# A change to a kernel

A Trainium2 kernel in Tile for eight cores. Each change is traced through the code before it is run; then its result is given, and at the end why.

## The inputs

From the reference program:

~~~python
D_MODEL = 1024
BATCH = 1
SEQ = 1024
DEPTH = 1
GLA_HEADS = 4
GLA_V = D_MODEL // 2
GLA_DV = GLA_V // GLA_HEADS
GLA_DK = GLA_DV // 2
GLA_QK = GLA_HEADS * GLA_DK
GLA_GATE_RANK = 16
GLA_GATE_NORMALIZER = 16.0
HGRN_HEADS = 4
HGRN_V = D_MODEL - GLA_V
HGRN_DV = HGRN_V // HGRN_HEADS
HGRN_DK = 128
HGRN_K = HGRN_HEADS * HGRN_DK
MIX_WIDTH = GLA_V + HGRN_V
CHUNK = 64
D_FF = 4 * D_MODEL
N_MOD = 6
EPS = 1e-6
IN_SPLITS = (GLA_QK, GLA_QK, GLA_V, GLA_GATE_RANK, GLA_V,
             HGRN_K, HGRN_K, HGRN_V, HGRN_V)
IN_WIDTH = sum(IN_SPLITS)
IN_OFFSETS = [int(o) for o in np.cumsum(IN_SPLITS)[:-1]]
kernel_name = "hymba_style_gla_hgrn2_adaln_layer"
_drawn_inputs = setup_float32
def setup_float32(seed: int = 0) -> dict:
    key = jax.random.key(0)
    ks = jax.random.split(key, 14)
    nrm = jax.random.normal
    f32 = jnp.float32
    return {
        "x": nrm(ks[0], (BATCH, SEQ, D_MODEL), f32),
        "c": nrm(ks[1], (BATCH, D_MODEL), f32),
        "w_ada": nrm(ks[2], (DEPTH, D_MODEL, N_MOD * D_MODEL), f32) * (D_MODEL ** -0.5),
        "b_ada": nrm(ks[3], (DEPTH, N_MOD * D_MODEL), f32) * 0.02,
        "w_in": nrm(ks[4], (DEPTH, D_MODEL, IN_WIDTH), f32) * (D_MODEL ** -0.5),
        "gla_gate_w2": nrm(ks[5], (DEPTH, GLA_GATE_RANK, GLA_QK), f32) * (GLA_GATE_RANK ** -0.5),
        "gla_gate_b2": nrm(ks[6], (DEPTH, GLA_QK), f32) * 0.02,
        "gla_norm_g": 1.0 + 0.02 * nrm(ks[7], (DEPTH, GLA_DV), f32),
        "hgrn_lb_logits": nrm(ks[8], (DEPTH + 1, HGRN_K), f32) * 0.1,
        "hgrn_norm_g": 1.0 + 0.02 * nrm(ks[9], (DEPTH, HGRN_DV), f32),
        "w_out": nrm(ks[10], (DEPTH, MIX_WIDTH, D_MODEL), f32) * (MIX_WIDTH ** -0.5),
        "w_mlp1": nrm(ks[11], (DEPTH, D_MODEL, D_FF), f32) * (D_MODEL ** -0.5),
        "w_mlp2": nrm(ks[12], (DEPTH, D_FF, D_MODEL), f32) * (D_FF ** -0.5),
        "final_norm_g": 1.0 + 0.02 * nrm(ks[13], (D_MODEL,), f32),
    }
def setup_float32(seed=0):
    import zlib
    import numpy as np
    out = dict(_drawn_inputs(seed))
    spreads = {}
    factors = {'gla_gate_b2': 8.0,
     'gla_norm_g': 8.0,
     'hgrn_lb_logits': 8.0,
     'hgrn_norm_g': 8.0,
     'final_norm_g': 2.838}
    for name, (base, spread) in spreads.items():
        noise = np.random.default_rng([zlib.crc32(name.encode()), seed]).standard_normal(out[name].shape)
        drawn = base * np.exp(spread * noise) if base else spread * noise
        out[name] = __import__('jax').numpy.asarray(drawn.astype(out[name].dtype))
    for name, factor in factors.items():
        out[name] = (out[name] * factor).astype(out[name].dtype)
    return out
def setup_inputs():
    return {k: jnp.asarray(v).astype(jnp.bfloat16) for k, v in setup_float32(0).items()}
~~~

## The kernel

This version passes the check below.

~~~python
import ml_dtypes
import numpy as np
import concourse.bass as bass
import concourse.tile as tile
from concourse import mybir
from concourse.expressions import smax, smin
from contextlib import ExitStack
F32 = mybir.dt.float32
BF16 = mybir.dt.bfloat16
ACT = mybir.ActivationFunctionType
ALU = mybir.AluOpType
AX = mybir.AxisListType
ENG = mybir.EngineType
ALL = ("core_a", "core_b", "hbm")
GROUPS = [list(range(8))]
EPS = 1e-6
def input_shard_spec():
    return {
        "c": (None, ALL),
        "w_ada": (None, ALL, None),
    }
def _core_table():
    tab = np.zeros((8, 128, 8), np.float32)
    for r in range(8):
        h = float(r >= 4)
        g = 1.0 - h
        tab[r, :, 0] = h
        tab[r, :, 1] = g
        tab[r, :, 2] = -1.0 if g else 1.0
        tab[r, :, 3] = -g
        tab[r, :, 4] = 0.5 if h else 0.0
        if g:
            tab[r, :64, 4] = 0.125
        tab[r, :, 5] = 0.5 * h
        tab[r, :, 6] = 1.0 if h else 1.0 / 16.0
        tab[r, :, 7] = -tab[r, :, 6]
    return tab
def kernel(tc, ins, outs):
    nc = tc.nc
    out = outs[0]
    x, c, w_ada, b_ada = ins["x"], ins["c"], ins["w_ada"], ins["b_ada"]
    w_in, w2g, b2g = ins["w_in"], ins["gla_gate_w2"], ins["gla_gate_b2"]
    w_out, w_m1, w_m2 = ins["w_out"], ins["w_mlp1"], ins["w_mlp2"]
    core_tab = nc.inline_tensor(_core_table(), name="core_tab")
    mask_np = np.zeros((128, 64), np.float32)
    for s in range(128):
        mask_np[s, s % 64:] = 1.0
    cst_np = np.concatenate([np.eye(128, dtype=np.float32), mask_np], axis=1).astype(ml_dtypes.bfloat16)
    cst_d = nc.inline_tensor(cst_np, name="cst")
    pid = nc.partition_id(engines=[ENG.SP, ENG.Pool])
    mx = smax(pid - 4, 0)
    g = smin(smax(pid - 3, 0), 1)
    hd = pid - g * 4
    def at(v, hi):
        return nc.s_assert_within(v, 0, hi)
    with ExitStack() as st:
        per = st.enter_context(tc.tile_pool(name="per", bufs=1))
        psA = st.enter_context(tc.tile_pool(name="psA", bufs=1, space=bass.MemoryType.PSUM))
        early = per
        def bank(nm, tag, dt=F32):
            return psA.tile([128, 512 if dt == F32 else 1024], dt, name=nm, tag=tag)
        def ptile(sh, dt, nm, **kw):
            return per.tile(list(sh), dt, name=nm, **kw)
        mg0 = ptile([128, 8, 16], F32, "mg0")
        mg1 = ptile([128, 8, 32], F32, "mg1")
        mT = [ptile([128, 8, 64], BF16, f"mT{h}") for h in range(2)]
        xT = [ptile([128, 8, 8, 64], BF16, f"xT{h}", tag=f"xT{h}") for h in range(2)]
        ms = ExitStack()
        ms.enter_context(tc.manual_schedule(engines={ENG.PE, ENG.Activation, ENG.DVE, ENG.SP}))
        cx = ExitStack()
        cc = cx.enter_context(tc.collective(
            replica_groups=GROUPS, shared_outs=[mg0[:], mg1[:], mT[0][:], mT[1][:], xT[0][:], xT[1][:]], sems=6))
        big = []
        def after(i, j, why):
            tc.add_manual_dep(
                i.ins, j.ins.name,
                mybir.DependencyInfo(mybir.DependencyClass.Sync, mybir.DependencyReason.DATA), reason=why)
        def load(dst, src, depth=3):
            i = nc.sync.dma_start(out=dst, in_=src)
            big.append(i)
            if len(big) > depth:
                after(i, big[-1 - depth], "limit the loads in flight")
            return i
        def wcols(off, n):
            return w_in[0, :, bass.ds(at(off, 3600 - n), n)].rearrange("(k p) f -> p k f", p=128)
        xo = ptile([128, 1024], BF16, "xo")
        nc.sync.dma_start(out=xo[0:64, :], in_=x[0, bass.ds(at(pid * 64, 448), 64), :])
        nc.sync.dma_start(out=xo[64:128, :], in_=x[0, bass.ds(at(pid * 64 + 512, 960), 64), :])
        c_t = ptile([128, 1], BF16, "c_t")
        nc.scalar.dma_start(out=c_t[:], in_=c[0, :].rearrange("(p o) -> p o", o=1))
        wa0 = ptile([128, 2048], BF16, "wa0", tag="wa0")
        nc.scalar.dma_start(out=wa0[:], in_=w_ada[0, :, 0:2048])
        cst = ptile([128, 192], BF16, "cst")
        nc.scalar.dma_start(out=cst[:], in_=cst_d[:, :])
        ident, mask = cst[:, 0:128], cst[:, 128:192]
        bada_t = ptile([56, 128], BF16, "bada_t")
        nc.scalar.dma_start(out=bada_t[0:48, :], in_=b_ada[0, :].rearrange("(j p) -> j p", p=128))
        nc.scalar.dma_start(out=bada_t[48:56, :], in_=ins["final_norm_g"][:].rearrange("(j p) -> j p", p=128))
        wlr = ptile([128, 8, 16], BF16, "wlr")
        nc.sync.dma_start(out=wlr[:], in_=w_in[0, :, 1024:1040].rearrange("(k p) f -> p k f", p=128))
        tab = ptile([128, 8], F32, "tab")
        nc.gpsimd.dma_start(out=tab[:], in_=core_tab[bass.ds(pid, 1), :, :].rearrange("o p f -> (o p) f"))
        w2t = ptile([16, 128], BF16, "w2t")
        b2t = ptile([1, 128], BF16, "b2t")
        nc.gpsimd.memset(w2t[:], 0.0)
        nc.gpsimd.memset(b2t[:], 0.0)
        nc.gpsimd.dma_start(out=w2t[:, 0:64], in_=w2g[0, :, bass.ds(at(hd * 64, 192), 64)])
        nc.gpsimd.dma_start(out=b2t[:, 0:64], in_=b2g[:, bass.ds(at(hd * 64, 192), 64)])
        wz = ptile([128, 8, 128], BF16, "wz")
        wq = ptile([128, 8, 128], BF16, "wq")
        wv = ptile([128, 8, 128], BF16, "wv")
        wg = ptile([128, 8, 128], BF16, "wg")
        nc.sync.dma_start(out=wz[:], in_=wcols(pid * 128 + 1552, 128))
        nc.sync.dma_start(out=wq[:, :, 0:64], in_=wcols(pid * 64 + mx * 64 + g * 1296, 64))
        nc.sync.dma_start(out=wq[:, :, 64:128], in_=wcols(pid * 64 + mx * 64 + g * 1104 + 256, 64))
        lbl = ptile([128, 2], BF16, "lbl")
        ng = ptile([128, 2], BF16, "ng")
        for i in range(2):
            nc.sync.dma_start(
                out=lbl[:, i:i + 1],
                in_=ins["hgrn_lb_logits"][i, bass.ds(at(hd * 128, 384), 128)].rearrange("(p o) -> p o", o=1))
        nc.sync.dma_start(out=ng[:, 0:1], in_=ins["gla_norm_g"][0, :].rearrange("(p o) -> p o", o=1))
        nc.sync.dma_start(out=ng[:, 1:2], in_=ins["hgrn_norm_g"][0, :].rearrange("(p o) -> p o", o=1))
        flagH, flagG = tab[:, 0:1], tab[:, 1:2]
        ones = ptile([128, 128], BF16, "ones")
        nc.vector.memset(ones[:], 1.0)
        ones1 = ptile([1, 512], BF16, "ones1")
        nc.vector.memset(ones1[:], 1.0)
        epsc = ptile([128, 1], F32, "epsc")
        nc.vector.memset(epsc[:], EPS)
        scz = []
        for h in range(2):
            z = ptile([128, 4, 128], BF16, f"scz{h}")
            nc.vector.memset(z[:], 0.0)
            scz.append(z)
        warm = ptile([128, 512], BF16, "warm")
        nc.vector.memset(warm[:], 1.0)
        nc.scalar.preload_act_table_set("natural_log_exp_and_others")
        xs = ptile([128, 2], F32, "xs")
        sj = ptile([128, 1024], BF16, "sj")
        ct = ptile([128, 1], F32, "ct")
        nc.scalar.activation(ct[:], c_t[:], ACT.Exp, scale=-1.0)
        nc.scalar.activation(sj[:, 0:512], xo[:, 0:512], ACT.Square, accum_out=xs[:, 0:1])
        nc.vector.tensor_scalar(ct[:], ct[:], 1.0, None, op0=ALU.add)
        nc.vector.reciprocal(ct[:], ct[:])
        cs = ptile([128, 1], BF16, "cs")
        nc.vector.tensor_tensor(cs[:], c_t[:], ct[:], ALU.mult)
        nc.vector.scalar_tensor_tensor(sj[:, 512:], xo[:, 512:], 1.0, xo[:, 512:], ALU.mult, ALU.mult, accum_out=xs[:, 1:2])
        xr = ptile([128, 1], F32, "xr")
        nc.vector.tensor_tensor(xr[:], xs[:, 0:1], xs[:, 1:2], ALU.add)
        nc.scalar.activation(xr[:], xr[:], ACT.Ln, scale=1.0 / 1024, bias=epsc[:])
        nc.scalar.activation(xr[:], xr[:], ACT.Exp, scale=-0.5)
        xn = ptile([128, 1024], BF16, "xn")
        nc.vector.tensor_scalar(xn[:], xo[:], xr[:], None, op0=ALU.mult)
        pst = bank("pst", "p0", BF16)
        ptv = pst[:].rearrange("p (k c) -> p k c", k=8)
        for k in range(8):
            nc.tensor.transpose(ptv[:, k, :], xn[:, k * 128:(k + 1) * 128], ident)
        xnT = [ptile([128, 8, 64], BF16, f"xnT{h}") for h in range(2)]
        nc.vector.tensor_copy(xnT[0][:], ptv[:, :, 0:64])
        nc.scalar.copy(xnT[1][:], ptv[:, :, 64:128])
        psm = bank("psm", "p4")
        for j in range(16):
            nc.tensor.matmul(psm[:, j:j + 1], wa0[:, j * 128:(j + 1) * 128], cs[:], start=True, stop=True)
        mp0 = ptile([128, 16], F32, "mp0")
        nc.vector.tensor_copy(mp0[:], psm[:, 0:16])
        inc = cc.remote_dma_broadcast_einops(mg0[:], mp0[:], remote_sem=cc.sems[0], repeat="R p f -> S p R f")
        cc.wait_inc(cc.sems[0], inc, acquire=[mg0[:]])
        for h in range(2):
            inc = cc.remote_dma_broadcast_einops(
                xT[h][:].rearrange("p r k c -> p r (k c)"), xnT[h][:].rearrange("p k c -> p (k c)"),
                remote_sem=cc.sems[4 + h], repeat="R p f -> S p R f")
            cc.wait_inc(cc.sems[4 + h], inc, acquire=[xT[h][:]])
        psb = bank("psb", "p5", BF16)
        nc.tensor.transpose(psb[:, 0:56], bada_t[:], ident[0:56, 0:56])
        bad = ptile([128, 56], F32, "bad")
        nc.vector.tensor_copy(bad[:], psb[:, 0:56])
        xoT = ptile([128, 8, 128], BF16, "xoT")
        pso = bank("pso", "p1", BF16)
        pov = pso[:].rearrange("p (k c) -> p k c", k=8)
        for k in range(8):
            nc.tensor.transpose(pov[:, k, :], xo[:, k * 128:(k + 1) * 128], ident)
        nc.scalar.copy(xoT[:], pov)
        pslr = bank("pslr", "p5", BF16)
        plv = pslr[:].rearrange("p (k c) -> p k c", k=8)
        for k in range(8):
            nc.tensor.transpose(plv[0:16, k, :], wlr[:, k, :], ident)
        lrT = ptile([16, 8, 128], BF16, "lrT")
        nc.vector.tensor_copy(lrT[:], plv[0:16])
        nc.vector.tensor_scalar(w2t[:], w2t[:], tab[0:16, 1:2], None, op0=ALU.mult)
        nc.vector.tensor_scalar(b2t[:], b2t[:], tab[0:1, 1:2], None, op0=ALU.mult)
        wze = ptile([128, 8, 128], BF16, "wze")
        for hh in range(2):
            psz = bank(f"psz{hh}", f"p{6 + hh}")
            pzv = psz[:].rearrange("p (k c) -> p k c", k=4)
            for k in range(4):
                nc.tensor.matmul(pzv[:, k, :], lrT[:, hh * 4 + k, :], w2t[:], start=True, stop=True)
            nc.vector.scalar_tensor_tensor(wze[:, hh * 4:hh * 4 + 4, :], wz[:, hh * 4:hh * 4 + 4, :], flagH, pzv, ALU.mult, ALU.add)
        wm = bank("wm", "p2")
        for i in range(9):
            nc.tensor.matmul(wm[:], ones[:], warm[:], start=True, stop=True)
        k4 = ptile([128, 8], F32, "k4")
        lb, ck, ab, nck, gain = (k4[:, i:i + 1] for i in range(5))
        lf32 = ptile([128, 2], F32, "lf32")
        nc.vector.tensor_copy(lf32[:], lbl[:])
        lm = ptile([128, 1], F32, "lm")
        nc.vector.tensor_tensor(lm[:], lf32[:, 0:1], lf32[:, 1:2], ALU.max)
        nc.vector.tensor_scalar(lf32[:], lf32[:], lm[:], None, op0=ALU.subtract)
        nc.scalar.activation(lf32[:], lf32[:], ACT.Exp)
        gf = ptile([128, 2], F32, "gf")
        nc.vector.tensor_copy(gf[:], ng[:])
        nc.vector.tensor_tensor(gf[:, 0:1], gf[:, 0:1], flagG, ALU.mult)
        nc.vector.scalar_tensor_tensor(gain, gf[:, 1:2], flagH, gf[:, 0:1], ALU.mult, ALU.add)
        nc.vector.tensor_scalar(gain, gain, 0.5, None, op0=ALU.mult)
        ls = ptile([128, 1], F32, "ls")
        nc.vector.tensor_tensor(ls[:], lf32[:, 0:1], lf32[:, 1:2], ALU.add)
        nc.vector.reciprocal(ls[:], ls[:])
        nc.vector.scalar_tensor_tensor(lb, lf32[:, 0:1], ls[:], flagH, ALU.mult, ALU.mult)
        nc.vector.scalar_tensor_tensor(ck, lf32[:, 1:2], ls[:], flagH, ALU.mult, ALU.mult)
        nc.vector.tensor_tensor(ab, lb, flagG, ALU.add)
        nc.vector.tensor_scalar(nck, ck, -1.0, None, op0=ALU.mult)
        mod0 = ptile([128, 16], F32, "mod0")
        nc.vector.tensor_reduce(mod0[:], mg0[:].rearrange("p r j -> p j r"), axis=AX.X, op=ALU.add)
        nc.vector.tensor_tensor(mod0[:], mod0[:], bad[:, 0:16], ALU.add)
        m_i = nc.vector.tensor_scalar(mod0[:, 8:16], mod0[:, 8:16], 1.0, None, op0=ALU.add)
        after(load(wv[:], wcols(pid * 128 + g * 1552 + 512, 128)), m_i, "behind the gather")
        load(wg[:], wcols(pid * 128 + g * 1536 + 1040, 128))
        wa1 = []
        for i in range(2):
            t = ptile([128, 2048], BF16, f"wa1_{i}")
            load(t[:], w_ada[0, :, 2048 + i * 2048:4096 + i * 2048])
            wa1.append(t)
        wo = ptile([128, 8, 1024], BF16, "wo", tag="wo")
        for i in range(4):
            load(wo[:, i * 2:i * 2 + 2, :], w_out[0, i * 256:(i + 1) * 256, :].rearrange("(k p) f -> p k f", p=128))
        w1 = []
        for i in range(16):
            t = ptile([128, 8, 256], BF16, f"w1_{i}", tag=f"ring{i}")
            load(t[:], w_m1[0, :, i * 256:(i + 1) * 256].rearrange("(k p) f -> p k f", p=128))
            w1.append(t)
        xm = [ptile([128, 8, 512], BF16, f"xm{h}") for h in range(2)]
        def x_mod(h):
            for k in range(8):
                nc.vector.tensor_scalar(xm[h][:, k, :].rearrange("p (r c) -> p r c", r=8), xT[h][:, :, k, :], mod0[:, 8 + k:9 + k], mod0[:, k:k + 1], op0=ALU.mult, op1=ALU.add)
        zp, qp, gp, vp = [None] * 2, [None] * 2, [None] * 2, [None] * 2
        def proj(w, h, nm, tag, bias=None):
            ps = bank(f"ps_{nm}{h}", tag)
            for k in range(8):
                nc.tensor.matmul(ps[:], w[:, k, :], xm[h][:, k, :], start=(k == 0), stop=(k == 7 and bias is None))
            if bias is not None:
                nc.tensor.matmul(ps[:], bias[:], ones1[:], start=False, stop=True)
            return ps
        def proj_v(h, tag):
            ps = bank(f"vp{h}", tag)
            for r in range(4):
                for k in range(8):
                    nc.tensor.matmul(ps[:, r * 128:(r + 1) * 128], xm[h][:, k, r * 128:(r + 1) * 128], wv[:, k, :], start=(k == 0), stop=(k == 7))
            return ps
        def sb(nm, h, dt=BF16, sh=(128, 512)):
            return ptile(sh, dt, f"{nm}{h}")
        SG, W, LF, CUM, EP, EM, RHO, QR, KR, KT, V, U = ([None, None] for _ in range(12))
        mids = ptile([128, 17], F32, "mids")
        def z_a(h):
            SG[h] = sb("sg", h, F32)
            W[h] = sb("w", h, F32)
            nc.scalar.activation(SG[h][:], zp[h][:], ACT.Abs)
            nc.scalar.activation(SG[h][:], SG[h][:], ACT.Exp, scale=-1.0)
            nc.scalar.activation(SG[h][:], SG[h][:], ACT.Ln, bias=1.0)
        def z_w(h):
            nc.vector.scalar_tensor_tensor(W[h][:], zp[h][:], 0.0, SG[h][:], ALU.min, ALU.subtract)
        def z_b(h):
            LF[h] = sb("lf", h, F32)
            nc.scalar.activation(SG[h][:], W[h][:], ACT.Exp)
            nc.scalar.activation(LF[h][:], SG[h][:], ACT.Ln, scale=ck, bias=ab)
        def z_wg(h):
            nc.gpsimd.tensor_scalar(W[h][:], W[h][:], flagG, None, op0=ALU.mult)
        def z_scan(h):
            CUM[h] = sb("cum", h, F32)
            init = 0.0 if h == 0 else CUM[0][:, 511:512]
            nc.vector.tensor_tensor_scan(CUM[h][:], LF[h][:], W[h][:], init, ALU.add, ALU.add)
            cv = CUM[h][:].rearrange("p (n c) -> p n c", c=64)
            mid = cv[:, :, 31:32]
            nc.vector.tensor_tensor(LF[h][:].rearrange("p (n c) -> p n c", c=64), cv, mid.to_broadcast([128, 8, 64]), ALU.subtract)
            nc.vector.tensor_copy(mids[:, 1 + h * 8:9 + h * 8].unsqueeze(2), mid)
            RHO[h] = sb("rho", h, F32, (128, 8))
            lo = 1 - h
            nc.vector.tensor_tensor(RHO[h][:, lo:8], mids[:, 1 + h * 8 + lo:9 + h * 8], mids[:, h * 8 + lo:8 + h * 8], ALU.subtract)
        def z_exp(h):
            EP[h], EM[h] = sb("ep", h), sb("em", h)
            nc.scalar.activation(EM[h][:], LF[h][:], ACT.Exp, scale=tab[:, 7:8])
            lo = 1 - h
            nc.scalar.activation(RHO[h][:, lo:8], RHO[h][:, lo:8], ACT.Exp, scale=tab[:, 6:7])
            nc.scalar.activation(EP[h][:], LF[h][:], ACT.Exp, scale=tab[:, 6:7])
        def k_ts(h):
            KR[h] = sb("kr", h)
            nc.gpsimd.tensor_scalar(KR[h][:], SG[h][:], nck, ck, op0=ALU.mult, op1=ALU.add)
        def k_a(h):
            nc.vector.scalar_tensor_tensor(KR[h][0:64, :], qp[h][64:128, :], tab[0:64, 1:2], KR[h][0:64, :], ALU.mult, ALU.add)
        def q_act(h):
            QR[h] = sb("qr", h)
            nc.scalar.activation(QR[h][:], qp[h][:], ACT.Tanh, scale=0.5)
            nc.gpsimd.tensor_scalar(QR[h][:], QR[h][:], tab[:, 5:6], tab[:, 4:5], op0=ALU.mult, op1=ALU.add)
        def q_pre(h):
            nc.vector.tensor_tensor(QR[h][:], qp[h][:], QR[h][:], ALU.mult)
        def k_fin(h):
            nc.vector.tensor_tensor(KR[h][:], KR[h][:], EM[h][:], ALU.mult)
        def q_fin(h):
            nc.vector.tensor_tensor(QR[h][:], QR[h][:], EP[h][:], ALU.mult)
        def v_evac(h):
            V[h] = sb("v", h, BF16, (128, 4, 128))
            nc.scalar.copy(V[h][:], vp[h][:].rearrange("p (r c) -> p r c", c=128))
        def g_act(h):
            U[h] = sb("u", h)
            nc.scalar.activation(U[h][:], gp[h][:], ACT.Tanh, scale=0.5)
        def g_mul(h):
            nc.vector.scalar_tensor_tensor(U[h][:], U[h][:], 1.0, gp[h][:], ALU.add, ALU.mult)
        ktv = [None, None]
        def kt_pe(h):
            ktp = bank(f"ktp{h}", "p2", BF16)
            ktv[h] = ktp[:, 0:512].rearrange("p (r c) -> p r c", c=128)
            for r in range(4):
                nc.tensor.transpose(ktv[h][:, r, :], KR[h][:, r * 128:(r + 1) * 128], ident)
        def kt_ev(h):
            KT[h] = sb("kt", h, BF16, (128, 4, 128))
            nc.vector.tensor_copy(KT[h][:], ktv[h])
        scv = [None, None]
        def sc_pe(h):
            scp = bank(f"scp{h}", f"p{6 + h}")
            scv[h] = scp[:, 0:256].rearrange("p (r c) -> p r c", c=64)
            for n in range(8):
                lo = (n % 2) * 64
                nc.tensor.matmul(scv[h][lo:lo + 64, n // 2, :], KR[h][:, n * 64:n * 64 + 64], QR[h][:, n * 64:n * 64 + 64], start=True, stop=True)
        def sc_ev(h):
            for lo in (0, 64):
                nc.vector.tensor_tensor(scz[h][lo:lo + 64, :, lo:lo + 64], scv[h][lo:lo + 64], mask[lo:lo + 64].unsqueeze(1).to_broadcast([64, 4, 64]), ALU.mult)
        up = [None, None]
        def u_pe(h):
            up[h] = []
            for par in range(2):
                lo = par * 64
                ub = bank(f"up{h}{par}", f"p{4 + par}")
                uv = ub[:].rearrange("p (r c) -> p r c", c=128)
                for i in range(4):
                    nc.tensor.matmul(uv[:, i, :], KT[h][lo:lo + 64, i, :], V[h][lo:lo + 64, i, :], start=True, stop=True)
                up[h].append(uv)
        op = [None, None]
        Q = [None]
        TT = [[None] * 8, [None] * 8]
        def chain(h, fill=()):
            fill = list(fill)
            for n in range(8):
                u = up[h][n % 2][:, n // 2, :]
                Qn = ptile([128, 128], F32, f"Q{h}{n}", tag="Q", bufs=6)
                if h == 0 and n == 0:
                    nc.vector.tensor_copy(Qn[:], u)
                else:
                    T = ptile([128, 128], BF16, f"T{h}{n}", tag="T", bufs=8)
                    nc.vector.scalar_tensor_tensor(Qn[:], Q[0], RHO[h][:, n:n + 1], u, ALU.mult, ALU.add)
                    if fill:
                        fill.pop(0)()
                        nc.gpsimd.tensor_scalar(T[:], Q[0], RHO[h][:, n:n + 1], None, op0=ALU.mult)
                    else:
                        nc.vector.tensor_scalar(T[:], Q[0], RHO[h][:, n:n + 1], None, op0=ALU.mult)
                    TT[h][n] = T
                Q[0] = Qn[:]
            for f in fill:
                f()
        def intra(h):
            op[h] = bank(f"op{h}", f"p{h}")
            for i in range(4):
                nc.tensor.matmul(op[h][:, i * 128:i * 128 + 128], V[h][:, i, :], scz[h][:, i, :], start=(i == 0), stop=False)
        def inter(h):
            for n in range(8):
                if TT[h][n] is not None:
                    nc.tensor.matmul(op[h][:, n * 64:n * 64 + 64], TT[h][n][:], QR[h][:, n * 64:n * 64 + 64], start=False, stop=(n == 7))
        SQ = [None, None]
        def norm_a(h):
            SQ[h] = sb("sq", h)
            nc.scalar.activation(SQ[h][:], op[h][:], ACT.Square)
            nc.vector.scalar_tensor_tensor(U[h][:], op[h][:], gain, U[h][:], ALU.mult, ALU.mult)
        ssp = [None, None]
        def norm_pe(h):
            ssp[h] = bank(f"ssp{h}", f"p{6 + h}")
            nc.tensor.matmul(ssp[h][:], ones[:], SQ[h][:], start=True, stop=True)
        def norm_b(h):
            rn = W[h]
            nc.scalar.activation(rn[:], ssp[h][:], ACT.Ln, scale=1.0 / 128, bias=epsc[:])
            nc.scalar.activation(SQ[h][:], rn[:], ACT.Exp, scale=-0.5)
            nc.vector.tensor_tensor(U[h][:], U[h][:], SQ[h][:], ALU.mult)
            inc = cc.remote_dma_broadcast_einops(
                mT[h][:], U[h][:].rearrange("p (s f) -> p s f", s=8), remote_sem=cc.sems[2 + h], rearrange="R p S f -> S p R f")
            cc.wait_inc(cc.sems[2 + h], inc, acquire=[mT[h][:]])
        mod1 = ptile([128, 32], F32, "mod1")
        def mod_part():
            psm1 = bank("psm1", "p3")
            for j in range(32):
                nc.tensor.matmul(psm1[:, j:j + 1], wa1[j // 16][:, (j % 16) * 128:(j % 16 + 1) * 128], cs[:], start=True, stop=True)
            mp1 = ptile([128, 32], F32, "mp1")
            nc.scalar.copy(mp1[:], psm1[:, 0:32])
            inc = cc.remote_dma_broadcast_einops(mg1[:], mp1[:], remote_sem=cc.sems[1], repeat="R p f -> S p R f")
            cc.wait_inc(cc.sems[1], inc, acquire=[mg1[:]])
        def mod_fin():
            nc.vector.tensor_reduce(mod1[:], mg1[:].rearrange("p r j -> p j r"), axis=AX.X, op=ALU.add)
            nc.vector.tensor_tensor(mod1[:], mod1[:], bad[:, 16:48], ALU.add)
            nc.vector.tensor_scalar(mod1[:, 16:24], mod1[:, 16:24], 1.0, None, op0=ALU.add)
        x_mod(0)
        zp[0] = proj(wze, 0, "z", "p4", b2t)
        qp[0] = proj(wq, 0, "q", "p6")
        z_a(0)
        z_w(0)
        z_b(0)
        z_wg(0)
        k_ts(0)
        x_mod(1)
        zp[1] = proj(wze, 1, "z", "p5", b2t)
        qp[1] = proj(wq, 1, "q", "p7")
        z_scan(0)
        k_a(0)
        z_a(1)
        z_exp(0)
        z_w(1)
        k_fin(0)
        z_b(1)
        z_wg(1)
        k_ts(1)
        vp[0] = proj_v(0, "p0")
        v_evac(0)
        nc.scalar.preload_act_table_set("exp_and_others")
        q_act(0)
        q_act(1)
        kt_pe(0)
        kt_ev(0)
        vp[1] = proj_v(1, "p1")
        u_pe(0)
        z_scan(1)
        k_a(1)
        z_exp(1)
        v_evac(1)
        k_fin(1)
        q_pre(0)
        q_fin(0)
        mod_part()
        sc_pe(0)
        kt_pe(1)
        chain(0, [lambda: kt_ev(1), lambda: sc_ev(0), lambda: q_pre(1), lambda: q_fin(1)])
        gp[0] = proj(wg, 0, "g", "p3")
        g_act(0)
        u_pe(1)
        intra(0)
        sc_pe(1)
        inter(0)
        gp[1] = proj(wg, 1, "g", "p2")
        g_act(1)
        nc.scalar.preload_act_table_set("natural_log_exp_and_others")
        g_mul(0)
        chain(1, [lambda: sc_ev(1), lambda: norm_a(0), lambda: g_mul(1)])
        intra(1)
        norm_pe(0)
        norm_b(0)
        mod_fin()
        inter(1)
        norm_a(1)
        norm_pe(1)
        norm_b(1)
        cx.close()
        x1T = ptile([128, 8, 128], F32, "x1T")
        h2T = [None, None]
        def out_half(h):
            rs = slice(h * 64, h * 64 + 64)
            s2 = ptile([128, 8, 64], BF16, f"s2{h}")
            for b in range(2):
                yp = bank(f"yp{h}{b}", (("p3", "p4"), ("p5", "p2"))[h][b])
                yv = yp[:, 0:256].rearrange("p (m c) -> p m c", m=4)
                for m in range(4):
                    for k in range(8):
                        lo = (b * 4 + m) * 128
                        nc.tensor.matmul(yv[:, m, :], wo[:, k, lo:lo + 128], mT[h][:, k, :], start=(k == 0), stop=(k == 7))
                for i in range(4):
                    m = b * 4 + i
                    nc.vector.scalar_tensor_tensor(x1T[:, m, rs], yv[:, i, :], mod1[:, m:m + 1], xoT[:, m, rs], ALU.mult, ALU.add)
                nc.scalar.activation(s2[:, b * 4:b * 4 + 4, :], x1T[:, b * 4:b * 4 + 4, rs], ACT.Square)
            ssq = bank(f"ssq{h}", f"p{6 + h}")
            for m in range(8):
                nc.tensor.matmul(ssq[:, 0:64], ones[:], s2[:, m, :], start=(m == 0), stop=(m == 7))
            r2 = ptile([128, 64], F32, f"r2{h}")
            nc.scalar.activation(r2[:], ssq[:, 0:64], ACT.Ln, scale=1.0 / 1024, bias=epsc[:])
            nc.scalar.activation(r2[:], r2[:], ACT.Exp, scale=-0.5)
            hn = ptile([128, 8, 64], F32, f"hn{h}", tag=("wv", "wg")[h])
            nc.vector.tensor_tensor(hn[:], x1T[:, :, rs], r2[:].unsqueeze(1).to_broadcast([128, 8, 64]), ALU.mult)
            ht = ptile([128, 8, 64], BF16, f"h2T{h}")
            for m in range(8):
                nc.vector.tensor_scalar(ht[:, m, :], hn[:, m, :], mod1[:, 16 + m:17 + m], mod1[:, 8 + m:9 + m], op0=ALU.mult, op1=ALU.add)
            h2T[h] = ht
        uT = ptile([128, 32, 128], BF16, "uT", tag="xT0")
        nb = [0]
        def mlp1(h, q):
            rs = slice(h * 64, h * 64 + 64)
            pu = bank(f"pu{h}{q}", f"p{(0, 1, 6, 7)[nb[0] % 4]}")
            nb[0] += 1
            pv = pu[:].rearrange("p (j c) -> p j c", j=8)
            for j in range(8):
                w = w1[q * 4 + j // 2]
                for k in range(8):
                    nc.tensor.matmul(pv[:, j, :], w[:, k, (j % 2) * 128:(j % 2 + 1) * 128], h2T[h][:, k, :], start=(k == 0), stop=(k == 7))
            ur = ptile([128, 8, 64], BF16, f"ur{h}{q}", tag="ur", bufs=2)
            nc.scalar.activation(ur[:], pv, ACT.Relu)
            nc.vector.tensor_tensor(uT[:, q * 8:q * 8 + 8, rs], ur[:], ur[:], ALU.mult)
        out_half(0)
        mlp1(0, 0)
        out_half(1)
        every = ptile([128, 8, 1024], BF16, "every", tag="wo")
        cc2 = cx.enter_context(tc.collective(replica_groups=GROUPS, shared_outs=[every[:]], sems=1))
        for q in range(1, 4):
            mlp1(0, q)
            mlp1(1, q - 1)
        mlp1(1, 3)
        w2 = []
        for i in range(16):
            t = ptile([128, 2, 1024], BF16, f"w2_{i}", tag=f"ring{i}")
            load(t[:], w_m2[0, i * 256:(i + 1) * 256, :].rearrange("(k p) f -> p k f", p=128))
            w2.append(t)
        yv = [bank(f"y2{b}", f"p{b}")[:, 0:256].rearrange("p (m c) -> p m c", m=2) for b in range(4)]
        def mlp2(j, m):
            nc.tensor.matmul(yv[m // 2][:, m % 2, :], w2[j // 2][:, j % 2, m * 128:(m + 1) * 128], uT[:, j, :],
                             start=(j == 0 and m % 2 == 0), stop=(j == 31 and m % 2 == 1))
        for j in range(28):
            for m in range(8):
                mlp2(j, m)
        x2T = ptile([128, 8, 128], F32, "x2T", tag="wa0")
        sq2 = ptile([128, 8, 128], BF16, "sq2", tag="wz")
        xg = ptile([128, 8, 128], BF16, "xg", tag="xm0")
        ssf = bank("ssf", "p4")
        pf = bank("pf", "p5", BF16)
        pfv = pf[:].rearrange("p (m c) -> p m c", m=8)
        def fin_pe(b):
            for m in (2 * b, 2 * b + 1):
                nc.tensor.matmul(ssf[:, 0:1], sq2[:, m, :], ones[:, 0:1], start=(m == 0), stop=(m == 7))
                nc.tensor.transpose(pfv[:, m, :], xg[:, m, :], ident)
        for b in range(4):
            for m in (2 * b, 2 * b + 1):
                for j in range(28, 32):
                    mlp2(j, m)
            for m in (2 * b, 2 * b + 1):
                nc.vector.scalar_tensor_tensor(x2T[:, m, :], yv[b][:, m % 2, :], mod1[:, 24 + m:25 + m], x1T[:, m, :], ALU.mult, ALU.add)
                nc.vector.tensor_scalar(xg[:, m, :], x2T[:, m, :], bad[:, 48 + m:49 + m], None, op0=ALU.mult)
            nc.scalar.activation(sq2[:, 2 * b:2 * b + 2, :], x2T[:, 2 * b:2 * b + 2, :], ACT.Square)
            if b >= 2:
                fin_pe(b - 2)
        fin_pe(2)
        fin_pe(3)
        rf = ptile([128, 1], F32, "rf")
        nc.scalar.activation(rf[:], ssf[:, 0:1], ACT.Ln, scale=1.0 / 1024, bias=epsc[:])
        nc.scalar.activation(rf[:], rf[:], ACT.Exp, scale=-0.5)
        fin = ptile([128, 1024], BF16, "fin", tag="wq")
        nc.vector.tensor_scalar(fin[:, 0:640], pf[:, 0:640], rf[:], None, op0=ALU.mult)
        nc.scalar.activation(fin[:, 640:1024], pf[:, 640:1024], ACT.Copy, scale=rf[:])
        inc = cc2.remote_dma_broadcast_einops(every[:], fin[:], remote_sem=cc2.sems[0], repeat="R p f -> S p R f")
        cc2.wait_inc(cc2.sems[0], inc, acquire=[every[:]])
        cx.close()
        for h in range(2):
            nc.sync.dma_start(
                out=out[0, h * 512:(h + 1) * 512, :].rearrange("(r j) f -> j r f", j=64), in_=every[h * 64:(h + 1) * 64, :, :])
        ms.close()
~~~

## The check

Each version is built for the chip and then run in the instruction-level simulator with its race detector on. The run must end, and the outputs must be finite and agree with the reference within bounds. A version can fail by a data race, a semaphore race, a deadlock, NaN or inf, wrong values, a read of memory that it has not written, or a refusal by the build. The simulator fills memory that was never written with NaN and refuses most reads of bytes that still belong to an earlier tile. Tile gives a tile its slot at its first write; tiles of one tag take their slots in the order in which the code first writes them, while other ready work may be reordered; a deadlock over slots is found when the kernel is built. The race detector takes semaphore waits and drains, with what follows from them, as order. Queue order serves between TensorE's matmuls and transposes, except in the row-tile case below; on another engine it does not order a compute instruction's write after an earlier compute instruction's read, whatever the distance. It also counts as data races, when nothing orders them, two engines on one PSUM bank and 32-partition quadrant, reads included; two matmuls from different row tiles of one tiling mode into one bank and quadrant; and two Pool instructions in which different Q7 cores both read or both write the same 16 partitions, the cores being counted from each operand's start partition. A wait on an engine's compute instruction covers its earlier compute instructions. Most reads of SBUF or PSUM bytes last written under another tensor's name are refused, padding included.

## Change 1, to the kernel above

~~~diff
--- before.py
+++ after.py
@@ -4,6 +4,8 @@
 import concourse.tile as tile
 from concourse import mybir
 from concourse.expressions import smax, smin
+from concourse.libnrt import get_dma_mask_from_physical, logical_to_physical_core_id
+from concourse.replica_groups import PhysicalAddress
 from contextlib import ExitStack
 F32 = mybir.dt.float32
 BF16 = mybir.dt.bfloat16
@@ -64,12 +66,12 @@
         mg0 = ptile([128, 8, 16], F32, "mg0")
         mg1 = ptile([128, 8, 32], F32, "mg1")
         mT = [ptile([128, 8, 64], BF16, f"mT{h}") for h in range(2)]
-        xT = [ptile([128, 8, 8, 64], BF16, f"xT{h}", tag=f"xT{h}") for h in range(2)]
+        xT = [[ptile([128, 8, 4, 64], BF16, f"xT{h}{b}") for b in range(2)] for h in range(2)]
         ms = ExitStack()
         ms.enter_context(tc.manual_schedule(engines={ENG.PE, ENG.Activation, ENG.DVE, ENG.SP}))
         cx = ExitStack()
         cc = cx.enter_context(tc.collective(
-            replica_groups=GROUPS, shared_outs=[mg0[:], mg1[:], mT[0][:], mT[1][:], xT[0][:], xT[1][:]], sems=6))
+            replica_groups=GROUPS, shared_outs=[mg0[:], mg1[:], mT[0][:], mT[1][:], *(t[:] for p in xT for t in p)], sems=8))
         big = []
         def after(i, j, why):
             tc.add_manual_dep(
@@ -89,13 +91,13 @@
         c_t = ptile([128, 1], BF16, "c_t")
         nc.scalar.dma_start(out=c_t[:], in_=c[0, :].rearrange("(p o) -> p o", o=1))
         wa0 = ptile([128, 2048], BF16, "wa0", tag="wa0")
-        nc.scalar.dma_start(out=wa0[:], in_=w_ada[0, :, 0:2048])
         cst = ptile([128, 192], BF16, "cst")
         nc.scalar.dma_start(out=cst[:], in_=cst_d[:, :])
         ident, mask = cst[:, 0:128], cst[:, 128:192]
         bada_t = ptile([56, 128], BF16, "bada_t")
         nc.scalar.dma_start(out=bada_t[0:48, :], in_=b_ada[0, :].rearrange("(j p) -> j p", p=128))
         nc.scalar.dma_start(out=bada_t[48:56, :], in_=ins["final_norm_g"][:].rearrange("(j p) -> j p", p=128))
+        nc.sync.dma_start(out=wa0[:], in_=w_ada[0, :, 0:2048])
         wlr = ptile([128, 8, 16], BF16, "wlr")
         nc.sync.dma_start(out=wlr[:], in_=w_in[0, :, 1024:1040].rearrange("(k p) f -> p k f", p=128))
         tab = ptile([128, 8], F32, "tab")
@@ -167,10 +169,11 @@
         inc = cc.remote_dma_broadcast_einops(mg0[:], mp0[:], remote_sem=cc.sems[0], repeat="R p f -> S p R f")
         cc.wait_inc(cc.sems[0], inc, acquire=[mg0[:]])
         for h in range(2):
-            inc = cc.remote_dma_broadcast_einops(
-                xT[h][:].rearrange("p r k c -> p r (k c)"), xnT[h][:].rearrange("p k c -> p (k c)"),
-                remote_sem=cc.sems[4 + h], repeat="R p f -> S p R f")
-            cc.wait_inc(cc.sems[4 + h], inc, acquire=[xT[h][:]])
+            for b in range(2):
+                inc = cc.remote_dma_broadcast_einops(
+                    xT[h][b][:].rearrange("p r k c -> p r (k c)"), xnT[h][:, b * 4:b * 4 + 4, :].rearrange("p k c -> p (k c)"),
+                    remote_sem=cc.sems[4 + 2 * h + b], repeat="R p f -> S p R f")
+                cc.wait_inc(cc.sems[4 + 2 * h + b], inc, acquire=[xT[h][b][:]])
         psb = bank("psb", "p5", BF16)
         nc.tensor.transpose(psb[:, 0:56], bada_t[:], ident[0:56, 0:56])
         bad = ptile([128, 56], F32, "bad")
@@ -199,26 +202,6 @@
         wm = bank("wm", "p2")
         for i in range(9):
             nc.tensor.matmul(wm[:], ones[:], warm[:], start=True, stop=True)
-        k4 = ptile([128, 8], F32, "k4")
-        lb, ck, ab, nck, gain = (k4[:, i:i + 1] for i in range(5))
-        lf32 = ptile([128, 2], F32, "lf32")
-        nc.vector.tensor_copy(lf32[:], lbl[:])
-        lm = ptile([128, 1], F32, "lm")
-        nc.vector.tensor_tensor(lm[:], lf32[:, 0:1], lf32[:, 1:2], ALU.max)
-        nc.vector.tensor_scalar(lf32[:], lf32[:], lm[:], None, op0=ALU.subtract)
-        nc.scalar.activation(lf32[:], lf32[:], ACT.Exp)
-        gf = ptile([128, 2], F32, "gf")
-        nc.vector.tensor_copy(gf[:], ng[:])
-        nc.vector.tensor_tensor(gf[:, 0:1], gf[:, 0:1], flagG, ALU.mult)
-        nc.vector.scalar_tensor_tensor(gain, gf[:, 1:2], flagH, gf[:, 0:1], ALU.mult, ALU.add)
-        nc.vector.tensor_scalar(gain, gain, 0.5, None, op0=ALU.mult)
-        ls = ptile([128, 1], F32, "ls")
-        nc.vector.tensor_tensor(ls[:], lf32[:, 0:1], lf32[:, 1:2], ALU.add)
-        nc.vector.reciprocal(ls[:], ls[:])
-        nc.vector.scalar_tensor_tensor(lb, lf32[:, 0:1], ls[:], flagH, ALU.mult, ALU.mult)
-        nc.vector.scalar_tensor_tensor(ck, lf32[:, 1:2], ls[:], flagH, ALU.mult, ALU.mult)
-        nc.vector.tensor_tensor(ab, lb, flagG, ALU.add)
-        nc.vector.tensor_scalar(nck, ck, -1.0, None, op0=ALU.mult)
         mod0 = ptile([128, 16], F32, "mod0")
         nc.vector.tensor_reduce(mod0[:], mg0[:].rearrange("p r j -> p j r"), axis=AX.X, op=ALU.add)
         nc.vector.tensor_tensor(mod0[:], mod0[:], bad[:, 0:16], ALU.add)
@@ -238,15 +221,41 @@
             t = ptile([128, 8, 256], BF16, f"w1_{i}", tag=f"ring{i}")
             load(t[:], w_m1[0, :, i * 256:(i + 1) * 256].rearrange("(k p) f -> p k f", p=128))
             w1.append(t)
-        xm = [ptile([128, 8, 512], BF16, f"xm{h}") for h in range(2)]
+        xm = [[ptile([128, 4, 512], BF16, f"xm{h}{b}") for b in range(2)] for h in range(2)]
         def x_mod(h):
             for k in range(8):
-                nc.vector.tensor_scalar(xm[h][:, k, :].rearrange("p (r c) -> p r c", r=8), xT[h][:, :, k, :], mod0[:, 8 + k:9 + k], mod0[:, k:k + 1], op0=ALU.mult, op1=ALU.add)
+                b, i = k // 4, k % 4
+                d = xm[h][b][:, i, :].rearrange("p (r c) -> p r c", r=8)
+                if i == 1 or k == 6:
+                    nc.scalar.activation(d, xT[h][b][:, :, i, :], ACT.Identity, scale=mod0[:, 8 + k:9 + k], bias=mod0[:, k:k + 1])
+                else:
+                    nc.vector.tensor_scalar(d, xT[h][b][:, :, i, :], mod0[:, 8 + k:9 + k], mod0[:, k:k + 1], op0=ALU.mult, op1=ALU.add)
+        k4 = ptile([128, 8], F32, "k4")
+        lb, ck, ab, nck, gain = (k4[:, i:i + 1] for i in range(5))
+        def consts():
+            lf32 = ptile([128, 2], F32, "lf32")
+            nc.vector.tensor_copy(lf32[:], lbl[:])
+            lm = ptile([128, 1], F32, "lm")
+            nc.vector.tensor_tensor(lm[:], lf32[:, 0:1], lf32[:, 1:2], ALU.max)
+            nc.vector.tensor_scalar(lf32[:], lf32[:], lm[:], None, op0=ALU.subtract)
+            nc.scalar.activation(lf32[:], lf32[:], ACT.Exp)
+            gf = ptile([128, 2], F32, "gf")
+            nc.vector.tensor_copy(gf[:], ng[:])
+            nc.vector.tensor_tensor(gf[:, 0:1], gf[:, 0:1], flagG, ALU.mult)
+            nc.vector.scalar_tensor_tensor(gain, gf[:, 1:2], flagH, gf[:, 0:1], ALU.mult, ALU.add)
+            nc.vector.tensor_scalar(gain, gain, 0.5, None, op0=ALU.mult)
+            ls = ptile([128, 1], F32, "ls")
+            nc.vector.tensor_tensor(ls[:], lf32[:, 0:1], lf32[:, 1:2], ALU.add)
+            nc.vector.reciprocal(ls[:], ls[:])
+            nc.vector.scalar_tensor_tensor(lb, lf32[:, 0:1], ls[:], flagH, ALU.mult, ALU.mult)
+            nc.vector.scalar_tensor_tensor(ck, lf32[:, 1:2], ls[:], flagH, ALU.mult, ALU.mult)
+            nc.vector.tensor_tensor(ab, lb, flagG, ALU.add)
+            nc.vector.tensor_scalar(nck, ck, -1.0, None, op0=ALU.mult)
         zp, qp, gp, vp = [None] * 2, [None] * 2, [None] * 2, [None] * 2
         def proj(w, h, nm, tag, bias=None):
             ps = bank(f"ps_{nm}{h}", tag)
             for k in range(8):
-                nc.tensor.matmul(ps[:], w[:, k, :], xm[h][:, k, :], start=(k == 0), stop=(k == 7 and bias is None))
+                nc.tensor.matmul(ps[:], w[:, k, :], xm[h][k // 4][:, k % 4, :], start=(k == 0), stop=(k == 7 and bias is None))
             if bias is not None:
                 nc.tensor.matmul(ps[:], bias[:], ones1[:], start=False, stop=True)
             return ps
@@ -254,7 +263,7 @@
             ps = bank(f"vp{h}", tag)
             for r in range(4):
                 for k in range(8):
-                    nc.tensor.matmul(ps[:, r * 128:(r + 1) * 128], xm[h][:, k, r * 128:(r + 1) * 128], wv[:, k, :], start=(k == 0), stop=(k == 7))
+                    nc.tensor.matmul(ps[:, r * 128:(r + 1) * 128], xm[h][k // 4][:, k % 4, r * 128:(r + 1) * 128], wv[:, k, :], start=(k == 0), stop=(k == 7))
             return ps
         def sb(nm, h, dt=BF16, sh=(128, 512)):
             return ptile(sh, dt, f"{nm}{h}")
@@ -281,10 +290,10 @@
             cv = CUM[h][:].rearrange("p (n c) -> p n c", c=64)
             mid = cv[:, :, 31:32]
             nc.vector.tensor_tensor(LF[h][:].rearrange("p (n c) -> p n c", c=64), cv, mid.to_broadcast([128, 8, 64]), ALU.subtract)
-            nc.vector.tensor_copy(mids[:, 1 + h * 8:9 + h * 8].unsqueeze(2), mid)
+            nc.gpsimd.tensor_copy(mids[:, 1 + h * 8:9 + h * 8].unsqueeze(2), mid)
             RHO[h] = sb("rho", h, F32, (128, 8))
             lo = 1 - h
-            nc.vector.tensor_tensor(RHO[h][:, lo:8], mids[:, 1 + h * 8 + lo:9 + h * 8], mids[:, h * 8 + lo:8 + h * 8], ALU.subtract)
+            nc.gpsimd.tensor_tensor(RHO[h][:, lo:8], mids[:, 1 + h * 8 + lo:9 + h * 8], mids[:, h * 8 + lo:8 + h * 8], ALU.subtract)
         def z_exp(h):
             EP[h], EM[h] = sb("ep", h), sb("em", h)
             nc.scalar.activation(EM[h][:], LF[h][:], ACT.Exp, scale=tab[:, 7:8])
@@ -299,13 +308,13 @@
         def q_act(h):
             QR[h] = sb("qr", h)
             nc.scalar.activation(QR[h][:], qp[h][:], ACT.Tanh, scale=0.5)
-            nc.gpsimd.tensor_scalar(QR[h][:], QR[h][:], tab[:, 5:6], tab[:, 4:5], op0=ALU.mult, op1=ALU.add)
+            nc.vector.tensor_scalar(QR[h][:], QR[h][:], tab[:, 5:6], tab[:, 4:5], op0=ALU.mult, op1=ALU.add)
         def q_pre(h):
             nc.vector.tensor_tensor(QR[h][:], qp[h][:], QR[h][:], ALU.mult)
         def k_fin(h):
             nc.vector.tensor_tensor(KR[h][:], KR[h][:], EM[h][:], ALU.mult)
         def q_fin(h):
-            nc.vector.tensor_tensor(QR[h][:], QR[h][:], EP[h][:], ALU.mult)
+            nc.gpsimd.tensor_tensor(QR[h][:], QR[h][:], EP[h][:], ALU.mult)
         def v_evac(h):
             V[h] = sb("v", h, BF16, (128, 4, 128))
             nc.scalar.copy(V[h][:], vp[h][:].rearrange("p (r c) -> p r c", c=128))
@@ -338,7 +347,7 @@
             up[h] = []
             for par in range(2):
                 lo = par * 64
-                ub = bank(f"up{h}{par}", f"p{4 + par}")
+                ub = bank(f"up{h}{par}", (("p4", "p5"), ("p2", "p6"))[h][par])
                 uv = ub[:].rearrange("p (r c) -> p r c", c=128)
                 for i in range(4):
                     nc.tensor.matmul(uv[:, i, :], KT[h][lo:lo + 64, i, :], V[h][lo:lo + 64, i, :], start=True, stop=True)
@@ -358,6 +367,7 @@
                     nc.vector.scalar_tensor_tensor(Qn[:], Q[0], RHO[h][:, n:n + 1], u, ALU.mult, ALU.add)
                     if fill:
                         fill.pop(0)()
+                    if n % 2:
                         nc.gpsimd.tensor_scalar(T[:], Q[0], RHO[h][:, n:n + 1], None, op0=ALU.mult)
                     else:
                         nc.vector.tensor_scalar(T[:], Q[0], RHO[h][:, n:n + 1], None, op0=ALU.mult)
@@ -377,10 +387,11 @@
         def norm_a(h):
             SQ[h] = sb("sq", h)
             nc.scalar.activation(SQ[h][:], op[h][:], ACT.Square)
+        def norm_u(h):
             nc.vector.scalar_tensor_tensor(U[h][:], op[h][:], gain, U[h][:], ALU.mult, ALU.mult)
         ssp = [None, None]
         def norm_pe(h):
-            ssp[h] = bank(f"ssp{h}", f"p{6 + h}")
+            ssp[h] = bank(f"ssp{h}", ("p5", "p7")[h])
             nc.tensor.matmul(ssp[h][:], ones[:], SQ[h][:], start=True, stop=True)
         def norm_b(h):
             rn = W[h]
@@ -392,7 +403,7 @@
             cc.wait_inc(cc.sems[2 + h], inc, acquire=[mT[h][:]])
         mod1 = ptile([128, 32], F32, "mod1")
         def mod_part():
-            psm1 = bank("psm1", "p3")
+            psm1 = bank("psm1", "p5")
             for j in range(32):
                 nc.tensor.matmul(psm1[:, j:j + 1], wa1[j // 16][:, (j % 16) * 128:(j % 16 + 1) * 128], cs[:], start=True, stop=True)
             mp1 = ptile([128, 32], F32, "mp1")
@@ -406,12 +417,13 @@
         x_mod(0)
         zp[0] = proj(wze, 0, "z", "p4", b2t)
         qp[0] = proj(wq, 0, "q", "p6")
+        x_mod(1)
+        consts()
         z_a(0)
         z_w(0)
         z_b(0)
         z_wg(0)
         k_ts(0)
-        x_mod(1)
         zp[1] = proj(wze, 1, "z", "p5", b2t)
         qp[1] = proj(wq, 1, "q", "p7")
         z_scan(0)
@@ -426,40 +438,41 @@
         vp[0] = proj_v(0, "p0")
         v_evac(0)
         nc.scalar.preload_act_table_set("exp_and_others")
-        q_act(0)
-        q_act(1)
         kt_pe(0)
         kt_ev(0)
+        q_act(0)
         vp[1] = proj_v(1, "p1")
         u_pe(0)
         z_scan(1)
+        q_pre(0)
+        q_fin(0)
         k_a(1)
         z_exp(1)
+        q_act(1)
+        k_fin(1)
         v_evac(1)
-        k_fin(1)
-        q_pre(0)
-        q_fin(0)
-        mod_part()
+        kt_pe(1)
         sc_pe(0)
-        kt_pe(1)
-        chain(0, [lambda: kt_ev(1), lambda: sc_ev(0), lambda: q_pre(1), lambda: q_fin(1)])
         gp[0] = proj(wg, 0, "g", "p3")
         g_act(0)
+        chain(0, [lambda: kt_ev(1), lambda: q_pre(1), lambda: q_fin(1), lambda: sc_ev(0), lambda: None, lambda: g_mul(0)])
         u_pe(1)
+        sc_pe(1)
         intra(0)
-        sc_pe(1)
+        gp[1] = proj(wg, 1, "g", "p4")
         inter(0)
-        gp[1] = proj(wg, 1, "g", "p2")
         g_act(1)
+        norm_a(0)
         nc.scalar.preload_act_table_set("natural_log_exp_and_others")
-        g_mul(0)
-        chain(1, [lambda: sc_ev(1), lambda: norm_a(0), lambda: g_mul(1)])
-        intra(1)
+        chain(1, [lambda: sc_ev(1), lambda: None, lambda: norm_u(0), lambda: None, lambda: g_mul(1)])
+        mod_part()
         norm_pe(0)
         norm_b(0)
-        mod_fin()
+        intra(1)
         inter(1)
         norm_a(1)
+        norm_u(1)
+        mod_fin()
         norm_pe(1)
         norm_b(1)
         cx.close()
@@ -491,7 +504,7 @@
             for m in range(8):
                 nc.vector.tensor_scalar(ht[:, m, :], hn[:, m, :], mod1[:, 16 + m:17 + m], mod1[:, 8 + m:9 + m], op0=ALU.mult, op1=ALU.add)
             h2T[h] = ht
-        uT = ptile([128, 32, 128], BF16, "uT", tag="xT0")
+        uT = [ptile([128, 8, 128], BF16, f"uT{q}", tag=("sg0", "sg1", "cum0", "cum1")[q]) for q in range(4)]
         nb = [0]
         def mlp1(h, q):
             rs = slice(h * 64, h * 64 + 64)
@@ -504,7 +517,7 @@
                     nc.tensor.matmul(pv[:, j, :], w[:, k, (j % 2) * 128:(j % 2 + 1) * 128], h2T[h][:, k, :], start=(k == 0), stop=(k == 7))
             ur = ptile([128, 8, 64], BF16, f"ur{h}{q}", tag="ur", bufs=2)
             nc.scalar.activation(ur[:], pv, ACT.Relu)
-            nc.vector.tensor_tensor(uT[:, q * 8:q * 8 + 8, rs], ur[:], ur[:], ALU.mult)
+            nc.vector.tensor_tensor(uT[q][:, :, rs], ur[:], ur[:], ALU.mult)
         out_half(0)
         mlp1(0, 0)
         out_half(1)
@@ -514,21 +527,22 @@
             mlp1(0, q)
             mlp1(1, q - 1)
         mlp1(1, 3)
+        spare = ["wa1_0", "wa1_1", "xT00", "xT01", "xT10", "xT11", "xm00", "xm01", "xm10", "xm11"]
         w2 = []
         for i in range(16):
-            t = ptile([128, 2, 1024], BF16, f"w2_{i}", tag=f"ring{i}")
+            t = ptile([128, 2, 1024], BF16, f"w2_{i}", tag=spare[i] if i < len(spare) else f"ring{i - len(spare)}")
             load(t[:], w_m2[0, i * 256:(i + 1) * 256, :].rearrange("(k p) f -> p k f", p=128))
             w2.append(t)
         yv = [bank(f"y2{b}", f"p{b}")[:, 0:256].rearrange("p (m c) -> p m c", m=2) for b in range(4)]
         def mlp2(j, m):
-            nc.tensor.matmul(yv[m // 2][:, m % 2, :], w2[j // 2][:, j % 2, m * 128:(m + 1) * 128], uT[:, j, :],
+            nc.tensor.matmul(yv[m // 2][:, m % 2, :], w2[j // 2][:, j % 2, m * 128:(m + 1) * 128], uT[j // 8][:, j % 8, :],
                              start=(j == 0 and m % 2 == 0), stop=(j == 31 and m % 2 == 1))
         for j in range(28):
             for m in range(8):
                 mlp2(j, m)
         x2T = ptile([128, 8, 128], F32, "x2T", tag="wa0")
         sq2 = ptile([128, 8, 128], BF16, "sq2", tag="wz")
-        xg = ptile([128, 8, 128], BF16, "xg", tag="xm0")
+        xg = ptile([128, 8, 128], BF16, "xg", tag="lf0")
         ssf = bank("ssf", "p4")
         pf = bank("pf", "p5", BF16)
         pfv = pf[:].rearrange("p (m c) -> p m c", m=8)
@@ -554,8 +568,24 @@
         fin = ptile([128, 1024], BF16, "fin", tag="wq")
         nc.vector.tensor_scalar(fin[:, 0:640], pf[:, 0:640], rf[:], None, op0=ALU.mult)
         nc.scalar.activation(fin[:, 640:1024], pf[:, 640:1024], ACT.Copy, scale=rf[:])
-        inc = cc2.remote_dma_broadcast_einops(every[:], fin[:], remote_sem=cc2.sems[0], repeat="R p f -> S p R f")
-        cc2.wait_inc(cc2.sems[0], inc, acquire=[every[:]])
+        for arm in tc.SwitchCoreId([ENG.Pool]):
+            rank = arm.logical % 8
+            node = arm.node_id_4
+            base = arm.logical - rank
+            root = logical_to_physical_core_id(base, node)
+            if rank == 0:
+                cc2.wait_entry_barrier(synchronizes=[every[:]])
+                nc.gpsimd.tensor_copy(every[:, 0, :], fin[:])
+                inbound = 0
+                for src in range(1, 8):
+                    m = get_dma_mask_from_physical(logical_to_physical_core_id(base + src, node), root)
+                    inbound += bin(m).count("1")
+                cc2.wait_inc(cc2.sems[0], inbound, acquire=[every[:]])
+            else:
+                pa = PhysicalAddress.from_phys(root, node_id=node)
+                cc2.remote_dma(
+                    every[:, rank, :], fin[:], remote_sem=cc2.sems[0], pid=pa.pnc, routing_id=pa.rid,
+                    dma_engine_mask=get_dma_mask_from_physical(arm.pa.phys, root))
         cx.close()
         for h in range(2):
             nc.sync.dma_start(
~~~

### Trace

1. Hunks in order.
   - Imports: `get_dma_mask_from_physical`, `logical_to_physical_core_id`, `PhysicalAddress`.
   - `xT` becomes four tiles `[128, 8, 4, 64]`, and `sems=8`.
   - The `wa0` load moves to the SP queue.
   - The x broadcast is split by `b`.
   - The constants move into `consts()`.
   - `xm` becomes four tiles `[128, 4, 512]`, and `x_mod` puts some k on ScalarE.
   - `mids` and `RHO` go to Pool, the `q_act` affine to VectorE, `q_fin` to Pool.
   - `up1` banks become p2 and p6, `ssp0` p5, `psm1` p5, `gp[1]` p4.
   - `chain` alternates the T engine. `norm_u` is split out and the main sequence is reordered.
   - `uT` becomes four tiles on tags sg0, sg1, cum0, cum1. `w2` uses ten spare tags and ring0..5. `xg` goes to lf0.
   - The last broadcast becomes a gather to rank 0 inside `tc.SwitchCoreId([ENG.Pool])`.

2. Do the split gather semaphores overlap? `4 + 2 * h + b` gives 4, 5, 6, 7. mg0 uses 0, mg1 uses 1, mT uses 2 and 3, so all eight are distinct. The source `xnT[h][:, b * 4:b * 4 + 4, :]` is 256 elements and each destination row is 4*64 = 256. For k=0, b=0, i=0; for k=5, b=1, i=1; for k=7, b=1, i=3. The same b, i pair reaches `proj` as `k // 4`, `k % 4`. Indices agree.

3. Is the ScalarE part of `x_mod` legal? k=1, 5, 6 go to `ACT.Identity` with `[128,1]` fp32 scale and bias. The Trainium skill's "ScalarE: Activation LUTs" page defines ACTIVATE as func(scale*in+bias), which is the same affine form. All eight k are written once per h before `proj` reads them.

4. Does anything read `ck`, `ab`, `nck` or `gain` before `consts()`? The call follows `x_mod(1)` and precedes `z_a(0)`. The first users are `z_b(0)` (`scale=ck, bias=ab`) and `k_ts(0)`. `lbl`, `ng` and `tab` are loaded early. Written first.

5. Pool operands. `mids`, `CUM` and `RHO` are SBUF, as are `QR` and `EP`. No PSUM tile reaches Pool, since `q_pre` with `qp[h]` stays on VectorE. For h=0, `RHO[0][:, 1:8]` reads mids 2:9 and 1:8, while the copy wrote 1:9. For h=1 it reads 9:17 and 8:16, with 9:17 written then. Column 0 is never read. Both Pool instructions start at partition 0, so each Q7 core reads its own 16 partitions. RHO column 0 of h=0 stays unwritten, but `chain(0)` skips it at n=0 and the Exp starts at `lo`=1.

6. Can a bank's next tile be written ahead of a read of the former one, in the code's order?
   - p2: wm, ktp0 (read by `kt_ev(0)`), ktp1 (read in fill 1 of `chain(0)`), up10 (`u_pe(1)`, after the chain), yp11. Clear.
   - p3: gp0, last read by `g_mul(0)` in fill 6, then yp00.
   - p4: psm, zp0, up00, gp1. up00 is read at even n of `chain(0)`, and the gp1 projection stands after it.
   - p5: zp1, up01, psm1, ssp0, yp10. psm1 is written after `chain(1)`, is copied to mp1, and then ssp0 comes.
   - p6: qp0, scp0, up11, ssq0. `q_pre(0)` precedes `sc_pe(0)`; `sc_ev(0)` is fill 4, before `u_pe(1)`.
   - p7: qp1, scp1, ssp1. `q_pre(1)` is fill 2, before `sc_pe(1)`.
   - p0 and p1: vp0 is evacuated before op0, vp1 before op1.
   No slot cycle appears.

7. Chain by hand. In `chain(0)`, n=0 copies u. n=1 writes Q1, runs `kt_ev(1)`, then Pool writes T from the old `Q[0]`. n=4 runs `sc_ev(0)` and VectorE writes T. n=7 has no fill left and Pool writes T. `Q[0]` changes only after T, so T holds the intended state. T uses eight slots: seven tiles in half 0, and T10 takes the eighth. T11 reuses T01's slot, whose reader `inter(0)` is issued before `chain(1)`. In `chain(1)` the fills at n=0, 2, 4 are `sc_ev(1)`, `norm_u(0)`, `g_mul(1)`. `U[0]` already passed through `g_mul(0)`, and `norm_a(0)` stands before the chain.

8. Do the reordered producers precede their users? `k_fin(1)` follows `z_exp(1)`, `kt_pe(1)` follows `k_fin(1)`, and `v_evac(1)` comes before `u_pe(1)`. `q_fin(0)` has EP[0] from `z_exp(0)`. `mod_fin` comes before `out_half`, after the mg1 wait. The sends for mg1 and mT[0] depend on no peer's later state, so the Pool waits form no circle.

9. Tag sizes. Each uT tile is 8*128*2 = 2048 bytes, and sg and cum are 512*4 = 2048. w2 is 4096 bytes. wa1 is 2048*2 = 4096, xT 8*4*64*2 = 4096, xm 4*512*2 = 4096. xg is 2048 on lf0 at 2048. Readers of sg (`k_ts`), cum (`z_scan`) and lf (`z_exp`) stand far earlier. CUM[0]'s last column is read by `z_scan(1)`, also earlier. The first ten w2 loads wait for `mod_part`, `x_mod` and projections already issued. ring0..5 hold w1 tiles whose last use is `mlp1(1, 1)`. No growth and no cycle.

10. Final gather, rank 0. Pool waits for the entry barrier, copies `every[:, 0, :]` from fin, and sums the mask bits of seven senders. It then waits on `cc2.sems[0]` for that sum. Senders use the same `get_dma_mask_from_physical(phys, root)`, so the count matches if each engine raises one, which the Trainium skill's "DMA: Bandwidth & Descriptors" page gives for ordinary DMAs. Slices 0 to 7 are disjoint and all land.

11. Final gather, rank 3. Its arm runs only `cc2.remote_dma(every[:, rank, :], fin[:], ... pid=pa.pnc ...)`. The destination is the root's `every`. Which line fills rank 3's own `every`? The old broadcast, with "R p f -> S p R f", did so on every core, and it is removed. The local copy is under `if rank == 0`. No peer addresses rank 3, because every sender uses `root`.

12. Is the read on rank 3 also removed? `nc.sync.dma_start(out=out[0, ...], in_=every[h * 64:(h + 1) * 64, :, :])` stands outside the switch, on SP, and runs on all eight cores. `every` has `tag="wo"`, 8*1024*2 = 16384 bytes, exactly the bytes of `wo`. Those were last written by the four `w_out` loads under the name `wo`. On ranks 1 to 7 the DMA reads bytes that still belong to the earlier tile, on every schedule. If entering the collective cleared them instead, they would be unwritten, which is the same class. How the builder marks `shared_outs` is not printed; no printed line writes them.

13. Weighing. Steps 2 to 10 close. The fault of steps 11 and 12 is certain from the printed lines on seven of the eight cores. Wrong output on those cores would come only after the refused read. The doubt left is whether the simulator holds the non-root cores to that rule. The forecast is a refused read of `every` in the output DMA.

Verdict before the run: it reads memory that it has not written, or goes out of bounds (chance of passing: 35 in 100).

### Result

The version read memory that it had not written, or went out of bounds.

~~~text
concourse.bass_interp.WorkerFailure: Worker process crashed during simulation: 5 (exit code 1)
Worker 5 raised RuntimeError: Attempt to read data for sbuf tensor every_1156 (id: 151) accessed memory that's potentially conflicting with
- wo_408 (line 65, id: 51)
~~~

## Trying a fix

Steps 11 and 12 found this fault. Worker 5 is a non-root core, `every_1156` is its unfilled gather tile, and `wo_408` is the earlier owner under tag `wo`. The repair supplies the removed all-core broadcast, because every core still stores `every` to `out`.

~~~diff
--- before.py
+++ after.py
@@ -569,22 +569,6 @@
         nc.vector.tensor_scalar(fin[:, 0:640], pf[:, 0:640], rf[:], None, op0=ALU.mult)
         nc.scalar.activation(fin[:, 640:1024], pf[:, 640:1024], ACT.Copy, scale=rf[:])
-        for arm in tc.SwitchCoreId([ENG.Pool]):
-            rank = arm.logical % 8
-            node = arm.node_id_4
-            base = arm.logical - rank
-            root = logical_to_physical_core_id(base, node)
-            if rank == 0:
-                cc2.wait_entry_barrier(synchronizes=[every[:]])
-                nc.gpsimd.tensor_copy(every[:, 0, :], fin[:])
-                inbound = 0
-                for src in range(1, 8):
-                    m = get_dma_mask_from_physical(logical_to_physical_core_id(base + src, node), root)
-                    inbound += bin(m).count("1")
-                cc2.wait_inc(cc2.sems[0], inbound, acquire=[every[:]])
-            else:
-                pa = PhysicalAddress.from_phys(root, node_id=node)
-                cc2.remote_dma(
-                    every[:, rank, :], fin[:], remote_sem=cc2.sems[0], pid=pa.pnc, routing_id=pa.rid,
-                    dma_engine_mask=get_dma_mask_from_physical(arm.pa.phys, root))
+        inc = cc2.remote_dma_broadcast_einops(every[:], fin[:], remote_sem=cc2.sems[0], repeat="R p f -> S p R f")
+        cc2.wait_inc(cc2.sems[0], inc, acquire=[every[:]])
         cx.close()
         for h in range(2):
~~~

Each core receives all eight slices of `every`, and `acquire=[every[:]]` makes both output DMAs wait for the full count. The restored lines are those of the passing kernel, with the same shapes, collective and single semaphore, so no space is added. The other parts of the change stay. The remaining risk is that the early stop hid a race or a wrong value in the reordered Pool work or reused tags; steps 2 to 9 show none. Chance of passing: 86 in 100.

The patched version passed the check.

The pass confirms the missing writer: every core's `every` is filled again, and the fault is cured without extra order. The patch gives up one part of the change, the gather to rank 0; its three imported names are left unused. The other hunks passed only together. A root-only output store was not tested, and the patched version was not run on a chip.

## Why change 1 failed

The deciding rule comes from the check: most reads of SBUF or PSUM bytes last written under another tensor's name are refused, and the output DMA's read of `every` is one of them. Before the change, the broadcast with `repeat="R p f -> S p R f"` pushed each core's `fin` into every core's `every`, and `acquire=[every[:]]` made the output DMAs wait for it. No wait could repair the gather off the root, since no data is sent there. On a chip (not run) those cores would store old weights without a fault, while rank 0's gathered data would be the same.

The trace in hindsight. The forecast was right. Steps 11 and 12 decided it: no writer of `every` off the root, and an output read on all cores. Step 10 is false in "It then waits on `cc2.sems[0]`": by default `wait_inc` executes nothing on Pool, and later accesses of `every` wait for the count. The output DMA stands after the join of the arms, where the other arms' count is padded up to the root's, so on ranks 1 to 7 it waits for no data. If step 8's "the Pool waits form no circle" means the `wait_inc` calls, it errs likewise: the calls themselves execute nothing on Pool. Step 10's one increment per engine no longer matters in the patched version, which has no gather. The doubt in step 13, whether non-root cores are held to the rule, is settled by worker 5. Its wrong output on seven cores cannot arise in the patched version, which sends them the result.

To carry over. When a broadcast to all cores becomes a gather to one root, check every later read of the destination that still runs on the other cores, and find who writes those bytes there, above all when the tile reuses another tile's slot.
